# A change to a kernel

A Trainium2 kernel in raw Bass. Each change is traced through the code before it is run; then its result is given, and at the end why.

## The inputs

From the reference program:

~~~python
D_MODEL = 2048
BATCH = 1
SEQ = 256
DEPTH = 1
DEC_BATCH = 8
DEC_SEQ = 4
PAST_LEN = 1024
PAGE_SIZE = 128
MIX_W = D_MODEL
ATT_W = MIX_W // 2
POOL_W = MIX_W - ATT_W
ATT_HEAD_DIM = 128
ATT_HEADS = ATT_W // ATT_HEAD_DIM
POOL_WINDOWS = (2, 4, 8, 16)
POOL_GROUP_W = POOL_W // len(POOL_WINDOWS)
POOL_HIST = max(POOL_WINDOWS) - 1
IN_W = 3 * ATT_W + ATT_HEADS + POOL_W
Q_BLOCK = 128
PEER_HEADS = 8
PEER_NKEYS = 128
PEER_EXPERTS = PEER_NKEYS * PEER_NKEYS
PEER_TOPK = 16
PEER_QDIM = 256
PEER_HALF = PEER_QDIM // 2
PEER_BLOCK = 128
NORM_EPS = 1e-6
NEG_INF = -1e30
kernel_name = 'fox_pool_peer_hybrid_step'
~~~

The reference program's inputs, by name, type and shape:

~~~text
x_prompt: float32 [1, 256, 2048]
x_sample: float32 [8, 4, 2048]
c_prompt: float32 [1, 2048]
c_sample: float32 [8, 2048]
cache_k: float32 [1, 80, 128, 8, 128]
cache_v: float32 [1, 80, 128, 8, 128]
cache_logf: float32 [1, 80, 128, 8]
state_pool: float32 [1, 8, 15, 1024]
page_table: int32 [8, 8]
w_ada: float32 [1, 2048, 12288]
b_ada: float32 [1, 12288]
g_pre_mix: float32 [1, 2048]
g_post_mix: float32 [1, 2048]
g_pre_ffn: float32 [1, 2048]
g_post_ffn: float32 [1, 2048]
w_in: float32 [1, 2048, 4104]
b_f: float32 [1, 8]
w_pool: float32 [1, 4, 256, 256]
pool_scale: float32 [1, 1024]
w_out: float32 [1, 2048, 2048]
w_peer_q: float32 [1, 2048, 2048]
peer_subkeys: float32 [1, 8, 2, 128, 128]
peer_u: float32 [1, 16384, 2048]
peer_v: float32 [1, 16384, 2048]
~~~

## The kernel

This version passes the check below. Parts that the changes do not touch are left out, as marked.

~~~python
import numpy as np
import concourse.bass as bass
from concourse import mybir
F32 = mybir.dt.float32
U32 = mybir.dt.uint32
I32 = mybir.dt.int32
ALU = mybir.AluOpType
ACT = mybir.ActivationFunctionType
AX_X = mybir.AxisListType.X
P = 128
D = 2048
KC = D // P
NP_TOK, NB, NQ = 256, 8, 4
NS_TOK = NB * NQ
NT = NP_TOK + NS_TOK
NROW = 1 + NB
HEADS, HD = 8, 128
PAGES = 8
POOL_PAGES = 80
HIST = 15
WINDOWS = (2, 4, 8, 16)
SK = 128
TOPK = 16
SLOTS = 8
EPS = 1e-6
NEG = -1e30
LOWEST = -3.0e38
C_ID, C_ONE, C_NTRI, C_NONE, C_MASK, C_SUF = 0, 128, 256, 384, 512, 768
C_NT32, C_MNEW, C_IOTA, C_RC, C_PART, C_FOLD, C_END = 896, 928, 992, 1008, 1072, 1073, 1105
R_C, R_BADA, R_G, R_PS, R_BF, R_WF, R_END = 0, 144, 240, 304, 312, 320, 448
PHASES = [("ada01", 4, "AAAAAAAA"), ("p", 2, "WAWAWAWA"), ("q", 2, "WAWAWAWA"), ("kv0", 4, "WKKWKKAA"),
# ... lines 32 to 35 left out
class Phase:
    def __init__(self, rounds, kinds, used0, loads, gathers):
        self.rounds, self.kinds, self.used0 = rounds, kinds, used0
        self.gathers = [k in "KVUX" for k in kinds]
        self.inc = [32 if k in "KV" else 16 for k in kinds]
        self.base = [(gathers if g else loads)[r] for r, g in enumerate(self.gathers)]
def ring_plan():
    plan, used, loads, gathers = {}, 1, [0] * SLOTS, [0] * SLOTS
    for name, rounds, kinds in PHASES:
        ph = plan[name] = Phase(rounds, kinds, used, loads, gathers)
        for r in range(SLOTS):
            (gathers if ph.gathers[r] else loads)[r] += rounds * ph.inc[r]
        used += rounds
    return plan
PLAN = ring_plan()
class Order:
    def __init__(self, eng, sem):
        self.eng, self.sem, self.base, self.k = eng, sem, 0, 0
    def __call__(self, ins):
        self.k += 1
        ins.then_inc(self.sem, 1)
        self.eng.wait_ge(self.sem, self.base + self.k)
    def enter(self, i, per, first=0):
        self.start, self.per = self.base + self.k - first * per, per
        self.base, self.k = self.start + i * per, 0
    def leave(self, count):
        assert self.k == self.per, (self.k, self.per)
        self.base, self.k = self.start + count * self.per, 0
def build(nc, x_t, cst_in, prm_in, w_ada, w_in, w_out, w_pq, cache_k, cache_v, cache_f, pages_bc, pages_col,
          hist_in, sk_in, wpool_in, peer_u, peer_v, y_out, kv_out, lf_out, pool_out):
    sb = nc.alloc_sbuf_tensor
    ring = sb("ring", [P, SLOTS, D], F32)
# ... lines 68 to 73 left out
    cst = sb("cst", [P, C_END], F32)
# ... lines 75 to 84 left out
    PS = nc.alloc_psum_tensor("PS", [P, 8, 512], F32)
    psum_flat = PS[:, :, :].rearrange("p a b -> p (a b)")
    ident, ones = cst[:, C_ID:C_ID + P], cst[:, C_ONE:C_ONE + P]
    negtri, mask2 = cst[:, C_NTRI:C_NTRI + P], cst[:, C_MASK:C_MASK + 2 * P]
    suffix, fold = cst[:, C_SUF:C_SUF + P], cst[:, C_FOLD:C_FOLD + NS_TOK]
    negtri32 = cst[0:NS_TOK, C_NT32:C_NT32 + NS_TOK]
    masknew = cst[:, C_MNEW:C_MNEW + 64].rearrange("p (g j) -> p g j", g=2)
    cT = prm[:, R_C:R_C + KC * NROW].rearrange("p (k n) -> p k n", n=NROW)
    b_ada = prm[:, R_BADA:R_BADA + 6 * KC]
# ... lines 94 to 98 left out
    uF = uT[:, :, :].rearrange("p a b -> p (a b)")
    mF = mixT[:, :, :].rearrange("p a b -> p (a b)")
    vF = vnat[:, :, :].rearrange("p a b -> p (a b)")
    NA = 8 * (HIST + NP_TOK)
    NX = NA + 8 * NB * (HIST + NQ)
    def ext(prompt, sample):
        return (prompt.rearrange("p (c t) -> p c t", c=8), sample.rearrange("p (c b t) -> p c b t", c=8, b=NB))
    extA, extB = (ext(mF[:, n * NA:(n + 1) * NA], vF[:, n * (NX - NA):(n + 1) * (NX - NA)]) for n in range(2))
    pT = uT[:, 24:32, :]
    lfg = mF[0:64, 0:1024]
    lfp = mF[:, 1024:1536].rearrange("p (g h) -> p g h", h=HEADS)
    lfsuf = mF[:, 1536:2048].rearrange("p (g h) -> p g h", h=HEADS)
    bias = mF[:, 0:2048].rearrange("p (g n m) -> p g n m", g=2, n=PAGES)
    hist = uF[:, 4608:5568].rearrange("p (c b t) -> p c b t", c=8, b=NB)
    pool_st = uF[:, 5568:6648]
    wpool = vF[:, 0:2048].rearrange("p (g c d) -> p g c d", g=4, c=2)
    sqsum = hF[:, 0:NT]
    S_sb = [hF[:, 3400 + 256 * n:3656 + 256 * n] for n in range(4)]
    PT = [work[:, 5432 + 384 * n:5432 + 384 * (n + 1)] for n in range(2)]
    qz = work[:, 0:2048].rearrange("p (h b m) -> p h b m", b=NB, h=HEADS)
    Pnat = work[:, 3384:5432].rearrange("p (g n) -> p g n", g=2)
    Snew = work[:, 6200:6264].rearrange("p (g j) -> p g j", g=2)
    PnT = work[0:32, 6264:6520].rearrange("p (g m) -> p g m", g=2)
    lfrows = work[0:NS_TOK, 6520:6648]
    PTs = hF[:, 0:2048].rearrange("p (g n m) -> p g n m", g=2, n=PAGES)
    Og = work[:, 0:2048].rearrange("p (g n) -> p g n", g=2)
    h2n = uF[:, 0:3 * D].rearrange("p (t n) -> p t n", t=3)
    scr = uF[:, 6144:8192]
    act, gel, wgt = (uF[:, 8192 + n * P:8320 + n * P] for n in range(3))
    q2T = work[:, 0:KC * NT].rearrange("p (k t) -> p k t", k=KC)
    q2rep = work[:, KC * NT:KC * NT + D].rearrange("p (k t) -> p k t", k=KC)
    skT = vF[:, 0:D].rearrange("p (k n) -> p k n", k=KC)
    fT = hT
    v16 = mF[:, 0:256].rearrange("p (k n) -> p k n", n=TOPK)
    i16 = mF[:, 256:512].bitcast(U32).rearrange("p (k n) -> p k n", n=TOPK)
    i16f = mF[:, 512:768].rearrange("p (k n) -> p k n", n=TOPK)
    top = mF[:, 768:896].rearrange("p (h n) -> p h n", n=TOPK)
    sel, sela, selb = (mF[:, 896 + n * P:1024 + n * P].bitcast(U32).rearrange("p (h n) -> p h n", n=TOPK)
                       for n in range(3))
    saf, sbf, e1, e2 = (mF[:, 1280 + n * P:1408 + n * P].rearrange("p (h n) -> p h n", n=TOPK) for n in range(4))
    eidx = mF[:, 1792:1920]
    gate = mF[:, 1920:2048].rearrange("p (h n) -> p h n", n=TOPK)
    gsum = mF[:, 2048:2056]
    grec = mF[:, 2056:2064]
    gate2 = mF[:, 2064:2096]
    fsum = mF[:, 2096:2224]
    fsq = mF[:, 2304:4352]
    def sem(name):
        return nc.alloc_semaphore(name)
    landed = [sem(f"landed{n}") for n in range(SLOTS)]
    gathered = [sem(f"gathered{n}") for n in range(SLOTS)]
    used = [sem(f"used{n}") for n in range(SLOTS)]
    emptied = [sem(f"emptied{n}") for n in range(7)]
    (x_in, cst_ready, prm_ready, pages_in, hist_ready, wpool_ready, sk_ready, out_done) = map(sem, (
        "x_in", "cst_ready", "prm_ready", "pages_in", "hist_ready", "wpool_ready", "sk_ready", "out_done"))
    dve_own = sem("dve_own")
    sq_ready, ssq_done, var_ready, std_ready = map(sem, ("sq_ready", "ssq_done", "var_ready", "std_ready"))
    sqsum_ready, h2mul_ready, fsum_ready = sem("sqsum_ready"), sem("h2mul_ready"), sem("fsum_ready")
    biasT_done, bias_kept, k_kept = sem("biasT_done"), sem("bias_kept"), sem("k_kept")
    ada_summed, cstage_ready = sem("ada_summed"), sem("cstage_ready")
    silu_ready, adanat_kept, adaT_done, ada_kept = map(sem, ("silu_ready", "adanat_kept", "adaT_done", "ada_kept"))
    pgidx_ready, lfg_in, lfpT_done, lfp_kept, suf_done, suf_kept = map(sem, (
        "pgidx_ready", "lfg_in", "lfpT_done", "lfp_kept", "suf_done", "suf_kept"))
    h_ready, lf_done, lfabs_ready, lfexp_ready, lfu_ready, lfln_ready, lf_ready = map(sem, (
        "h_ready", "lf_done", "lfabs_ready", "lfexp_ready", "lfu_ready", "lfln_ready", "lf_ready"))
    kv_sent, pool_sent, pstage_ready = sem("kv_sent"), sem("pool_sent"), sem("pstage_ready")
    qz_ready, new_done, newmax_ready, negmax_ready, exp_ready = map(sem, (
        "qz_ready", "new_done", "newmax_ready", "negmax_ready", "exp_ready"))
    vnT_done, vn_kept, pooled_ready, pmap_done = map(sem, ("vnT_done", "vn_kept", "pooled_ready", "pmap_done"))
    fold_done, fold_kept = sem("fold_done"), sem("fold_kept")
    vn1_kept, a1_ready, hact_ready, zT_done, z_kept = map(sem, ("vn1_kept", "a1_ready", "hact_ready", "zT_done", "z_kept"))
    s_done, smax_ready, p_exp, p_ready, pT_done, pT_kept, att_done, att_kept = map(sem, (
        "s_done", "smax_ready", "p_exp", "p_ready", "pT_done", "pT_kept", "att_done", "att_kept"))
    psT_done, psT_kept, den_ready, og_kept, oT_done, oT_kept = map(sem, (
        "psT_done", "psT_kept", "den_ready", "og_kept", "oT_done", "oT_kept"))
    x1_ready, h2_ready, h2T_done, h2n_kept = map(sem, ("x1_ready", "h2_ready", "h2T_done", "h2n_kept"))
    sc_done, sc_read, gsub_ready, gexp_ready = map(sem, ("sc_done", "sc_read", "gsub_ready", "gexp_ready"))
    uidx_ready, act_ready, gelu_ready, f_ready, fT_done, fT_kept, y_ready = map(sem, (
        "uidx_ready", "act_ready", "gelu_ready", "f_ready", "fT_done", "fT_kept", "y_ready"))
    UNITS = 2 * HEADS
    OUT_FILLS = (15, 15, 6, 4)
    TILE_ROWS = (P, P, NS_TOK)
    TILE_COLS = [(0, P), (P, 2 * P), (2 * P, NT)]
    def arrived(eng, ph, r, i):
        eng.wait_ge((gathered if ph.gathers[r] else landed)[r], i * ph.inc[r] + (ph.base[r] + ph.inc[r]))
    block = nc.Block()
    blk = block.__enter__()
    @blk.sync
    def _(sp):
        for r in range(SLOTS):
            sp.sem_inc(used[r], 1)
        sp.dma_start(prm[:, :], prm_in).then_inc(prm_ready, 16)
        sp.dma_start(cst[:, :], cst_in).then_inc(cst_ready, 16)
        def stream(phase, tile_of, start=0, end=None):
            ph = PLAN[phase]
            with sp.Fori(start, end or ph.rounds) as i:
                for r in range(SLOTS):
                    if not ph.gathers[r]:
                        kind = ph.kinds[r]
                        sp.wait_ge(used[r], i + ph.used0)
                        sp.dma_start(ring[:, r, :], tile_of(kind, ph.kinds[:r].count(kind), i)).then_inc(landed[r], 16)
        stream("ada01", lambda kind, n, i: w_ada[i * SLOTS + n], 0, 1)
        sp.dma_start(xT[:, :, :], x_t).then_inc(x_in, 16)
        stream("ada01", lambda kind, n, i: w_ada[i * SLOTS + n], 1)
        sp.dma_start(hist[:, :, :, :], hist_in).then_inc(hist_ready, 16)
        stream("p", lambda kind, n, i: w_in[i * 4 + (24 + n)] if kind == "W" else w_ada[i * 4 + (2 * KC + n)])
        sp.wait_ge(lf_ready, 1)
        sp.dma_start(lf_out[0:2 * P].rearrange("(t p) h -> p t h", p=P), lfs[:, 5, 0:2, :]).then_inc(out_done, 16)
        sp.dma_start(lf_out[2 * P:NT], lfs[0:NS_TOK, 5, 2, :]).then_inc(out_done, 16)
        stream("q", lambda kind, n, i: w_in[i * 4 + n] if kind == "W" else w_ada[i * 4 + (2 * KC + 8 + n)])
        sp.wait_ge(pstage_ready, 1)
        sp.dma_start(pool_out, pool_st).then_inc(pool_sent, 16)
        stream("kv0", lambda kind, n, i: w_in[i * 2 + (8 + n)] if kind == "W" else w_ada[i * 2 + (4 * KC + n)])
        sp.wait_ge(pooled_ready, 1)
        sp.dma_start(wpool[:, :, :, :], wpool_in).then_inc(wpool_ready, 16)
        stream("kv1", lambda kind, n, i: w_in[i * 2 + (16 + n)] if kind == "W" else w_ada[i * 2 + (4 * KC + 8 + n)])
        for b in range(2):
            sp.wait_ge(emptied[b], 1 + OUT_FILLS[b])
        sp.wait_ge(used[1], PLAN["v"].used0 + 4)
        sp.dma_start(kv_out, uT[:, 8:24, :]).then_inc(kv_sent, 16)
        stream("out", lambda kind, n, i: w_out[i * 4 + n] if kind == "O" else w_ada[i * 4 + (3 * KC + n)])
        sp.wait_ge(used[0], PLAN["out"].used0 + 1)
        sp.dma_start(skT, sk_in).then_inc(sk_ready, 16)
        stream("ada5", lambda kind, n, i: w_ada[i * SLOTS + (5 * KC + n)])
        stream("pq0", lambda kind, n, i: w_pq[n])
        stream("pq1", lambda kind, n, i: w_pq[i * 3 + (4 + n)])
        for t, (c0, c1) in enumerate(TILE_COLS):
            sp.wait_ge(y_ready, t + 1)
            sp.dma_start(y_out[:, :, c0:c1], xT[:, :, c0:c1]).then_inc(out_done, 16)
# ... lines 228 to 231 left out
    def _(pool):
# ... lines 233 to 235 left out
        pool.indirect_dma_start(out=lfg, out_offset=None, in_=cache_f,
                                in_offset=bass.IndirectOffsetOnAxis(ap=pg_col[:, 0:1], axis=0)).then_inc(lfg_in, 16)
        def gather(phase, index, col0, table, per, first=0, end=None):
            ph = PLAN[phase]
            mine = [r for r in range(SLOTS) if ph.gathers[r]]
            width = D // per
            for i in range(first, end or ph.rounds):
                for n, r in enumerate(mine):
                    at = (i * len(mine) + n) * per + col0
                    pool.wait_ge(used[r], i + ph.used0)
                    for m in range(per):
                        pool.indirect_dma_start(
                            out=ring[:, r, width * m:width * (m + 1)], out_offset=None, in_=table,
                            in_offset=bass.IndirectOffsetOnAxis(ap=index[:, at + m:at + m + 1], axis=0),
                        ).then_inc(gathered[r], 16)
        pool.wait_ge(silu_ready, 1)
        ph = PLAN["q"]
        with pool.Fori(0, ph.rounds) as i:
            pool.wait_ge(used[7], i + ph.used0)
            nc.gpsimd.tensor_copy(cstage[:, :, :], cT[:, bass.ds(i * 4 + 8, 4), :]).then_inc(cstage_ready, 1)
        pool.wait_ge(pgidx_ready, 1)
        pg_rows = pg_i[:, :].bitcast(U32)
# ... lines 258 to 277 left out
    def _(a):
        fn = nc.scalar.activation
# ... lines 280 to 285 left out
        def root(n, c0=0, c1=NT):
            a.wait_ge(var_ready, n + 1)
            fn(rstd[:, c0:c1], rstd[:, c0:c1], ACT.Sqrt).then_inc(std_ready, 1)
        def keep_adanat(count, bank=7):
            a.wait_ge(ada_summed, count)
            fn(ada_nat[:, :], PS[:, bank, :], ACT.Copy).then_inc(adanat_kept, 1)
        keep_adanat(1)
        root(0)
# ... lines 294 to 298 left out
        a.wait_ge(zT_done, 1)
        fn(rstd[0:HEADS, :], PS[0:HEADS, 6, 0:NT], ACT.Copy).then_inc(z_kept, 1)
        a.wait_ge(lfabs_ready, 1)
        fn(lfs[:, 1], lfs[:, 1], ACT.Exp).then_inc(lfexp_ready, 1)
        a.wait_ge(lfu_ready, 1)
        fn(lfs[:, 3], lfs[:, 2], ACT.Ln).then_inc(lfln_ready, 1)
        def evacuate(phase, kind, chunk0, banks, one):
            ph = PLAN[phase]
            slots = [r for r in range(SLOTS) if ph.kinds[r] == kind]
            with a.Fori(0, ph.rounds) as i:
                for n, r in enumerate(slots):
                    a.wait_ge(used[r], i + (ph.used0 + 1))
                    bank = n % banks
                    one(i * len(slots) + (chunk0 + n), bank).then_inc(emptied[bank], 1)
        def keep_u(n, bank):
            return fn(uT[:, bass.ds(n, 1), :], PS[:, bank:bank + 1, 0:NT], ACT.Copy)
        def sampled_exp(g):
            a.wait_ge(negmax_ready, g + 1)
            fn(Pnat[:, g, :], Pnat[:, g, :], ACT.Exp, bias=mxs[:, 64 + g:65 + g],
               accum_out=mxs[:, 66 + g:67 + g]).then_inc(exp_ready, 1)
            fn(Snew[:, g, :], Snew[:, g, :], ACT.Exp, bias=mxs[:, 64 + g:65 + g],
               accum_out=mxs[:, 68 + g:69 + g]).then_inc(exp_ready, 1)
        def keep_psT(g):
            a.wait_ge(psT_done, g + 1)
            fn(PTs[:, g].rearrange("p (a b) m -> p a (b m)", a=2), PS[:, 2:4, :], ACT.Copy)
            fn(PnT[:, g, :], PS[0:32, 6, P * g:P * (g + 1)], ACT.Copy).then_inc(psT_kept, 1)
        evacuate("p", "W", 24, 4, keep_u)
        evacuate("q", "W", 0, 4, keep_u)
        keep_adanat(3)
        evacuate("kv0", "W", 8, 2, keep_u)
        for n in range(8):
            a.wait_ge(pmap_done, n + 1)
            fn(mixT[:, 8 + n, :], PS[:, n % 3, 0:NT], ACT.Copy,
               scale=prm[:, R_PS + n:R_PS + n + 1]).then_inc(emptied[n % 3], 1)
        sampled_exp(0)
        a.wait_ge(pool_sent, 16)
# ... lines 335 to 338 left out
        a.wait_ge(vnT_done, 2)
        fn(vnat[:, 1, :].rearrange("p (a b) -> p a b", a=2), PS[:, 4:6, :], ACT.Copy).then_inc(vn1_kept, 1)
        def keep_og(g):
            a.wait_ge(used[7], PLAN["v"].used0 + 2 * (g + 1))
            fn(Og[:, g, :].rearrange("p (a b) -> p a b", a=2), PS[:, 6:8, :], ACT.Copy,
               scale=mxs[:, 72 + g:73 + g]).then_inc(og_kept, 1)
        def keep_pT(h):
            a.wait_ge(pT_done, 2 * h + 2)
            if h >= 2:
                a.wait_ge(att_done, h - 1)
            fn(PT[h % 2], PS[:, 2 + h % 2, 0:384], ACT.Copy).then_inc(pT_kept, 1)
        def keep_att(h):
            a.wait_ge(att_done, h + 1)
            fn(mixT[:, h, 0:NP_TOK], PS[:, 4 + h % 2, 0:NP_TOK], ACT.Copy).then_inc(att_kept, 1)
        for u in range(UNITS + 5):
            if u < UNITS:
# ... lines 355 to 371 left out
        def keep_m(n, bank):
            keep_u(n, bank)
            return fn(uT[:, bass.ds(n + KC, 1), :], PS[:, bank:bank + 1, 0:NT], ACT.Square)
        evacuate("out", "O", 0, 4, keep_m)
        keep_adanat(5)
# ... lines 377 to 385 left out
            last.then_inc(h2_ready, 1)
        def keep_q(n, bank):
            fn(q2T[:, bass.ds(n, 1), :], PS[:, bank:bank + 1, 0:NT], ACT.Copy)
            return fn(q2rep[:, bass.ds(n, 1), :].rearrange("p o (r t) -> p (o r) t", r=4),
                      PS[:, bank:bank + 1, NP_TOK:NT].broadcast_to([P, 4, NS_TOK]), ACT.Copy)
        def keep_h2n(t):
            a.wait_ge(h2T_done, t + 1)
            rows = TILE_ROWS[t]
            for q in range(P // rows):
                last = fn(h2n[rows * q:rows * (q + 1), t, :].rearrange("p (a b) -> p a b", a=4),
                          PS[0:rows, 0:4, :], ACT.Copy)
            last.then_inc(h2n_kept, 1)
        for n in range(4):
            bank = 5 + n % 2
            a.wait_ge(used[n], PLAN["pq0"].used0 + 1)
            keep_q(n, bank).then_inc(emptied[bank], 1)
            if n == 1:
                keep_h2n(0)
        keep_adanat(6)
        evacuate("pq1", "Q", 4, 3, keep_q)
        keep_h2n(1)
        keep_h2n(2)
        def exp_gates(t):
            a.wait_ge(gsub_ready, t + 1)
            fn(gate, gate, ACT.Exp).then_inc(gexp_ready, 1)
        exp_gates(0)
        for t, (c0, c1) in enumerate(TILE_COLS):
            n = P if t < 2 else NS_TOK
            a.wait_ge(act_ready, t + 1)
            fn(gel[:, 0:n], act[:, 0:n], ACT.Gelu).then_inc(gelu_ready, 1)
            if t < 2:
                exp_gates(t + 1)
            n = c1 - c0
            kept, squares = fT[:, :, c0:c1], fsq[:, 0:KC * n].rearrange("p (k m) -> p k m", k=KC)
            if t < 2:
                src = psum_flat[:, 0:KC * n].rearrange("p (k m) -> p k m", k=KC)
            else:
                a.wait_ge(fold_done, 1)
                fn(ada_nat[:, :], PS[:, 0, :], ACT.Copy).then_inc(fold_kept, 1)
                src = PS[:, 1, :].rearrange("p (c j m) -> p j c m", c=4, j=4)
                kept, squares = (b.rearrange("p (j c) m -> p j c m", c=4) for b in (kept, squares))
            a.wait_ge(fT_done, t + 1)
            fn(kept, src, ACT.Copy)
            if t:
                a.wait_ge(fsum_ready, t)
            fn(squares, src, ACT.Square).then_inc(fT_kept, 1)
            root(3 + t, c0, c1)
    @blk.tensor
    def _(pe):
        mm = nc.tensor.matmul
        fills = [0] * 7
        def ada_edge(opening, bank=7):
            for j in range(4):
                last = mm(PS[32 * j:32 * j + NROW, bank, :], mask2[:, 0:NROW], cst[:, 0:512],
                          start=opening, stop=not opening, skip_group_check=True)
            if not opening:
                last.then_inc(ada_summed, 1)
        def ada_tile(ph, r, i, c_rows, bank=7):
            arrived(pe, ph, r, i)
            for j in range(4):
                last = mm(PS[32 * j:32 * j + NROW, bank, :], c_rows, ring[:, r, 512 * j:512 * (j + 1)],
                          start=False, stop=False, skip_group_check=True)
            last.then_inc(used[r], 1)
        def turn_ada(count, bank=7):
            pe.wait_ge(adanat_kept, count)
            for c in range(4):
                last = nc.tensor.transpose(PS[:, bank, P * c:P * c + P], ada_nat[:, P * c:P * c + P], ident)
            last.then_inc(adaT_done, 1)
        def log_forget_turn():
            pe.wait_ge(lfg_in, 16)
            for h in range(HEADS):
                last = nc.tensor.transpose(PS[:, 5, 64 * h:64 * h + 64], lfg[:, P * h:P * h + P], ident[0:64, 0:64])
            last.then_inc(lfpT_done, 1)
        def log_forget_sums():
            pe.wait_ge(lfp_kept, 1)
            mm(PS[:, 5, :], suffix, lfp, start=True, stop=False)
            mm(PS[:, 5, :], ones, lfsuf, start=False, stop=True).then_inc(suf_done, 1)
        def log_forget_rows():
            pe.wait_ge(suf_kept, 1)
            for g in range(2):
                for n in range(PAGES):
                    last = nc.tensor.transpose(PS[:, (0, 2)[g] + n // 4, P * (n % 4):P * (n % 4) + P],
                                               bias[:, g, n, :], ident)
            last.then_inc(biasT_done, 1)
        pe.wait_ge(cst_ready, 16)
        pe.wait_ge(silu_ready, 1)
        between = {(1, 2): log_forget_turn, (1, 6): log_forget_sums, (1, 10): log_forget_rows}
        ph = PLAN["ada01"]
        for piece in range(2):
            pe.wait_ge(ada_kept, piece + 1)
            ada_edge(True)
            for k in range(KC):
                ada_tile(ph, k % SLOTS, piece * 2 + k // SLOTS, cT[:, k, :])
                if (piece, k) in between:
                    between[piece, k]()
            ada_edge(False)
            turn_ada(piece + 1)
            if piece == 0:
# ... lines 484 to 497 left out
        def chunk(ph, r, i, bank, fill, src, groups_ready=None):
            pe.wait_ge(emptied[bank], fill)
            arrived(pe, ph, r, i)
            for k in range(KC):
                if groups_ready is not None and k % 4 == 0:
                    pe.wait_ge(groups_ready, k // 4 + 1)
                last = mm(PS[:, bank, 0:NT], ring[:, r, P * k:P * (k + 1)], src[:, k, :],
                          start=(k == 0), stop=(k == KC - 1))
            last.then_inc(used[r], 1)
        def four_and_four(phase, src, staged):
            ph = PLAN[phase]
            with pe.Fori(0, ph.rounds) as i:
                for r in range(SLOTS):
                    if r % 2 == 0:
                        chunk(ph, r, i, r // 2, i + (fills[r // 2] + 1), src)
                    else:
                        if r == 1:
                            pe.wait_ge(cstage_ready, i + (staged + 1))
                        ada_tile(ph, r, i, cstage[:, r // 2, :])
            for b in range(4):
                fills[b] += ph.rounds
        def k_slots(ph, g, i, pair, r):
            for m in (r, r + 1):
                arrived(pe, ph, m, i)
            for h in range(HEADS):
                for b in range(4):
                    at = P * h + 1024 * (b % 2)
                    last = mm(PS[32 * b:32 * b + 32, 4 + pair, 0:P], qz[:, h, 4 * g + b, :],
                              ring[:, r + b // 2, at:at + P],
                              start=(h == 0), stop=(h == HEADS - 1), skip_group_check=True)
                    if h == HEADS - 1 and b % 2:
                        last.then_inc(used[r + b // 2], 1)
        pe.wait_ge(bias_kept, 1)
        pe.wait_ge(ada_kept, 3)
# ... lines 532 to 575 left out
        def turn_sampled_p(g):
            for n in range(PAGES):
                nc.tensor.transpose(PS[:, 2 + n // 4, P * (n % 4):P * (n % 4) + P], Pnat[:, g, P * n:P * n + P], ident)
            nc.tensor.transpose(PS[0:32, 6, P * g:P * (g + 1)], Snew[:, g, :], ident).then_inc(psT_done, 1)
        pe.wait_ge(newmax_ready, 1)
        pe.wait_ge(exp_ready, 2)
# ... lines 582 to 594 left out
        def scores(u):
            h, qt = u // 2, u % 2
            mm(PS[:, qt, 0:P * (qt + 1)], uT[:, h, P * qt:P * qt + P], uT[:, 8 + h, 0:P * (qt + 1)],
               start=True, stop=False, skip_group_check=True)
            mm(PS[:, qt, 0:P * (qt + 1)], lfs[:, 5, 0, h:h + 1].broadcast_to([P, P]),
               cst[:, C_NTRI:C_NTRI + P * (qt + 1)], start=False, stop=False, skip_group_check=True)
            if qt:
                mm(PS[:, qt, P:2 * P], lfs[:, 5, 1, h:h + 1].broadcast_to([P, P]), negtri,
                   start=False, stop=False, skip_group_check=True)
            mm(PS[:, qt, P * qt:P * (qt + 1)], ident, mask2[:, P:2 * P],
               start=False, stop=True, skip_group_check=True).then_inc(s_done, 1)
        def turn_p(u):
            h, qt = u // 2, u % 2
            pe.wait_ge(p_ready, u + 1)
            if qt == 0 and h >= 2:
                pe.wait_ge(pT_kept, h - 1)
            if qt == 0:
                last = nc.tensor.transpose(PS[:, 2 + h % 2, 0:P], S_sb[u % 4][:, 0:P], ident)
            else:
                nc.tensor.transpose(PS[:, 2 + h % 2, P:2 * P], S_sb[u % 4][:, 0:P], ident)
                last = nc.tensor.transpose(PS[:, 2 + h % 2, 2 * P:3 * P], S_sb[u % 4][:, P:2 * P], ident)
            last.then_inc(pT_done, 1)
        def attend(h):
            pe.wait_ge(pT_kept, h + 1)
            if h >= 2:
                pe.wait_ge(att_kept, h - 1)
            bank = 4 + h % 2
            mm(PS[:, bank, 0:2 * P], vnat[:, 0, P * h:P * h + P], PT[h % 2][:, 0:2 * P],
               start=True, stop=False, skip_group_check=True)
            mm(PS[:, bank, P:2 * P], vnat[:, 1, P * h:P * h + P], PT[h % 2][:, 2 * P:3 * P],
               start=False, stop=True, skip_group_check=True).then_inc(att_done, 1)
        def sampled_page(n):
            g, page = divmod(n, PAGES)
# ... lines 628 to 635 left out
            for c in range(2):
                for b in range(4):
# ... lines 638 to 641 left out
                    if c and b % 2:
                        last.then_inc(used[r + b // 2], 1)
        pe.wait_ge(vn_kept, 1)
        scores(0)
# ... lines 646 to 664 left out
        for h in range(HEADS):
            for g in range(2):
                c0 = 256 * (h % 2) + P * g
                last = nc.tensor.transpose(PS[:, h // 2, c0:c0 + P], Og[:, g, P * h:P * h + P], ident)
        last.then_inc(oT_done, 1)
        pe.wait_ge(oT_kept, 1)
        ada_edge(True)
        assert tuple(fills[0:4]) == OUT_FILLS
        four_and_four("out", mixT, 12)
        ada_edge(False)
        pe.wait_ge(sqsum_ready, 1)
        mm(PS[:, 6, 0:NT], ones, sqsum, start=True, stop=True).then_inc(ssq_done, 1)
        turn_ada(5)
        ph = PLAN["ada5"]
        pe.wait_ge(ada_kept, 6)
        ada_edge(True)
        for k in range(KC):
            ada_tile(ph, k % SLOTS, k // SLOTS, cT[:, k, :])
            if 3 <= k < 7:
                pe.wait_ge(sq_ready, k - 1)
                for m in range(4 * (k - 3), 4 * (k - 2)):
                    last = mm(PS[:, 6, 0:NT], ones, hT[:, m, :], start=(m == 0), stop=(m == KC - 1))
                if k == 6:
                    last.then_inc(ssq_done, 1)
        ada_edge(False)
        def key_scores(t, h0=0, h1=HEADS):
            for k in range(2 * h0, 2 * h1):
                lhs = q2T[:, k, P * t:P * t + P] if t < 2 else q2rep[:, k, :]
                last = mm(PS[:, 4 + k // 4, P * (k % 4):P * (k % 4) + P], lhs, skT[:, k, :], start=True, stop=True)
            last.then_inc(sc_done, 1)
        def turn_h2(t):
            rows = TILE_ROWS[t]
            for k in range(KC):
                last = nc.tensor.transpose(PS[0:rows, k // 4, P * (k % 4):P * (k % 4) + P],
                                           hT[:, k, P * t:P * t + rows], ident)
            last.then_inc(h2T_done, 1)
        ph = PLAN["pq0"]
        pe.wait_ge(sk_ready, 16)
        for n in range(4):
            bank = 5 + n % 2
            chunk(ph, n, 0, bank, fills[bank] + 1, hT, h2_ready if n == 0 else None)
            fills[bank] += 1
            if n % 2:
                for b in (5, 6):
                    pe.wait_ge(emptied[b], fills[b] + 1)
                if n == 3:
                    pe.wait_ge(sc_read, 1)
                key_scores(0, n // 2, n // 2 + 1)
            if n == 1:
                for b in range(4):
                    pe.wait_ge(emptied[b], fills[b] + 1)
                turn_h2(0)
        turn_ada(6)
        pe.wait_ge(h2n_kept, 1)
        ph = PLAN["pq1"]
        for half in range(2):
            with pe.Fori(2 * half, 2 * half + 2) as i:
                for n in range(3):
                    chunk(ph, n, i, n, i + (fills[n] + 1), hT)
            for b in range(3):
                pe.wait_ge(emptied[b], fills[b] + 2 * half + 3)
            pe.wait_ge(sc_read, 2 + half)
            pe.wait_ge(ada_kept, 7)
            key_scores(0, 2 + 3 * half, 5 + 3 * half)
        for b in range(3):
            fills[b] += ph.rounds
        turn_h2(1)
        pe.wait_ge(h2n_kept, 2)
        turn_h2(2)
        pe.wait_ge(sc_read, 4)
        key_scores(1)
        for t, rows in enumerate(TILE_ROWS):
            pe.wait_ge(f_ready, t + 1)
            if t == 0:
                pe.wait_ge(h2n_kept, 3)
            if t < 2:
                for k in range(KC):
                    last = nc.tensor.transpose(psum_flat[:, rows * k:rows * (k + 1)],
                                               h2n[:, t, P * k:P * (k + 1)], ident)
            else:
                for j in range(4):
                    last = mm(PS[32 * j:32 * j + 32, 0, :], fold, h2n[:, t, 512 * j:512 * (j + 1)],
                              start=True, stop=True, skip_group_check=True)
                last.then_inc(fold_done, 1)
                pe.wait_ge(fold_kept, 1)
                for c in range(4):
                    last = nc.tensor.transpose(PS[:, 1, P * c:P * c + P], ada_nat[:, P * c:P * c + P], ident)
            last.then_inc(fT_done, 1)
            pe.wait_ge(fT_kept, t + 1)
            pe.wait_ge(fsum_ready, t + 1)
            mm(PS[:, 0, 0:rows], ones, fsum[:, 0:rows], start=True, stop=True).then_inc(ssq_done, 1)
            if t == 0:
                pe.wait_ge(sc_read, 5)
                key_scores(2)
    @blk.vector
    def _(dve):
        own = Order(dve, dve_own)
        v = nc.vector
        def norm(n, c0=0, c1=NT, bank=6, meanwhile=None):
            dve.wait_ge(ssq_done, n + 1)
            v.tensor_scalar(rstd[:, c0:c1], PS[:, bank, 0:c1 - c0], 1.0 / D, EPS, ALU.mult,
                            ALU.add).then_inc(var_ready, 1)
            if meanwhile:
                meanwhile()
            dve.wait_ge(std_ready, n + 1)
            own(v.reciprocal(rstd[:, c0:c1], rstd[:, c0:c1]))
        def rows9(a, n=NQ):
            return a[:, :, 1:NROW].unsqueeze(3).broadcast_to([P, KC, NB, n])
        def by_batch(a):
            return a.rearrange("p k (b i) -> p k b i", i=NQ)
        def add_gated(src, G, c0=0, c1=NT):
            c = min(c1, NP_TOK)
            if c > c0:
                for k in range(KC):
                    last = v.scalar_tensor_tensor(xT[:, k, c0:c], src[:, k, c0:c], G[:, k, 0:1], xT[:, k, c0:c],
                                                  ALU.mult, ALU.add)
            if c1 == NT:
                new = src[:, :, NP_TOK:NT]
                own(v.tensor_tensor(by_batch(new), by_batch(new), rows9(G), ALU.mult))
                last = v.tensor_tensor(xT[:, :, NP_TOK:NT], xT[:, :, NP_TOK:NT], new, ALU.add)
            return last
        def over_tokens(c0=0, c1=NT):
            return rstd[:, c0:c1].unsqueeze(1).broadcast_to([P, KC, c1 - c0])
        def keep_ada(count, n, bank=7):
            dve.wait_ge(adaT_done, count)
            return v.tensor_tensor(
                adaT[:, bass.ds(n * KC, KC), :].rearrange("p (j c) n -> p c j n", c=4),
                PS[:, bank, :].rearrange("p (c j n) -> p c j n", c=4, j=4)[:, :, :, 0:NROW],
                b_ada[:, bass.ds(n * KC, KC)].rearrange("p (j c) -> p c j", c=4).unsqueeze(3)
                .broadcast_to([P, 4, 4, NROW]), ALU.add).then_inc(ada_kept, 1)
        def gain(n):
            return gains[:, n, :].unsqueeze(2).broadcast_to([P, KC, NROW])
        def stage_c(phase, k0, n):
            ph = PLAN[phase]
            with dve.Fori(0, ph.rounds) as i:
                dve.wait_ge(used[7], i + ph.used0)
                v.tensor_copy(cstage[:, 0:n, :], cT[:, bass.ds(i * n + k0, n), :]).then_inc(cstage_ready, 1)
        v.memset(PS[:, 7, :], 0.0).then_inc(ada_kept, 1)
        dve.sem_inc(k_kept, 1)
        own(v.memset(lfs[:, 0], 0.0))
        dve.wait_ge(pages_in, 32)
        own(v.tensor_copy(mxs[:, 0:64], pg_i[:, :]))
        dve.wait_ge(cst_ready, 16)
        own(v.tensor_scalar(mxs[:, 0:64], mxs[:, 0:64], float(P), cst[:, C_PART:C_PART + 1], ALU.mult, ALU.add))
        v.tensor_copy(pg_i[:, :], mxs[:, 0:64]).then_inc(pgidx_ready, 1)
        dve.wait_ge(prm_ready, 16)
# ... lines 811 to 902 left out
        for g in range(2):
            ph = PLAN[f"kv{g}"]
            with dve.Fori(0, ph.rounds) as i:
                dve.wait_ge(used[7], i + ph.used0)
                v.tensor_copy(cstage[:, 0:2, :], cT[:, bass.ds(i * 2 + 8 * g, 2), :]).then_inc(cstage_ready, 1)
                dve.wait_ge(used[5], i + (ph.used0 + 1))
                at = work[:, bass.ds(i * 256 + (3384 + 1024 * g), 256)].rearrange("p (a b) -> p a b", a=2)
                v.tensor_tensor(at, PS[:, 4:6, 0:P], at, ALU.add).then_inc(k_kept, 1)
# ... lines 911 to 927 left out
        def before_exp(u):
            dve.wait_ge(s_done, u + 1)
            own(v.tensor_reduce(mxs[:, 32 + u:33 + u], PS[:, u % 2, 0:P * (1 + u % 2)], AX_X, ALU.max))
            v.tensor_scalar(mxs[:, u:u + 1], mxs[:, 32 + u:33 + u], -1.0, None, ALU.mult).then_inc(smax_ready, 1)
        def after_exp(u):
            buf = S_sb[u % 4][:, 0:P * (1 + u % 2)]
            dve.wait_ge(p_exp, u + 1)
            own(v.reciprocal(mxs[:, 48 + u:49 + u], mxs[:, 16 + u:17 + u]))
            v.tensor_scalar(buf, buf, mxs[:, 48 + u:49 + u], None, ALU.mult).then_inc(p_ready, 1)
# ... lines 937 to 957 left out
        ph = PLAN["out"]
        with dve.Fori(0, ph.rounds) as i:
            own.enter(i, 4)
            dve.wait_ge(used[7], i + ph.used0)
            v.tensor_copy(cstage[:, :, :], cT[:, bass.ds(i * 4, 4), :]).then_inc(cstage_ready, 1)
            for n in range(4):
                dve.wait_ge(emptied[n], i + (OUT_FILLS[n] + 2))
# ... lines 965 to 990 left out
        def choose(t, h0=0, h1=HEADS):
# ... lines 992 to 1040 left out
            ms = slice(TOPK * h0, TOPK * h1)
            iota = cst[:, C_IOTA:C_IOTA + TOPK].unsqueeze(1).broadcast_to([P, TOPK * nh, TOPK])
            hit = scr.rearrange("p (m j) -> p m j", j=TOPK)[:, ms]
            hit4 = scr.rearrange("p (h m j) -> p h m j", h=HEADS, j=TOPK)[:, hs]
            keys = i16f.rearrange("p (h c) n -> p h c n", c=2)
            for c, (which, dst) in enumerate(((saf, e1), (sbf, e2))):
                own(v.tensor_tensor(hit, which.rearrange("p h n -> p (h n)")[:, ms].unsqueeze(2)
                                    .broadcast_to([P, TOPK * nh, TOPK]), iota, ALU.is_equal))
# ... lines 1049 to 1055 left out
            if t < 2:
                v.tensor_copy(uidx[:, t, ms], eidx[:, ms]).then_inc(uidx_ready, 1)
            else:
                for q in range(4):
                    rows = slice(32 * q, 32 * q + 32)
# ... lines 1061 to 1064 left out
            own(v.tensor_tensor(gate, top, top[:, :, 0:1].broadcast_to([P, HEADS, TOPK]), ALU.subtract))
            dve.sem_inc(gsub_ready, 1)
            yield
        def gates(t):
            dve.wait_ge(gexp_ready, t + 1)
            own(v.tensor_reduce(gsum, gate, AX_X, ALU.add))
            own(v.reciprocal(grec, gsum))
            own(v.tensor_tensor(gate, gate, grec.unsqueeze(2).broadcast_to([P, HEADS, TOPK]), ALU.mult))
            if t == 2:
                flat = gate.rearrange("p h n -> p (h n)")
                for q in range(4):
                    rows = slice(32 * q, 32 * q + 32)
                    last = v.tensor_copy(gate2[rows, :], flat[rows, 32 * q:32 * q + 32])
                own(last)
        def finish(t):
            c0, c1 = TILE_COLS[t]
            dve.wait_ge(fT_kept, t + 1)
            own(v.tensor_reduce(fsum[:, 0:c1 - c0], fsq[:, 0:KC * (c1 - c0)].rearrange("p (k m) -> p m k", k=KC),
                                AX_X, ALU.add))
            dve.sem_inc(fsum_ready, 1)
            yield
            norm(3 + t, c0, c1, bank=0)
            own(v.tensor_tensor(fT[:, :, c0:c1], fT[:, :, c0:c1], over_tokens(c0, c1), ALU.mult))
            yield
            add_gated(fT, G2, c0, c1).then_inc(y_ready, 1)
            yield
        def expert_products(t, phase, col0, i0, i1):
            ph = PLAN[phase]
            slots = [r for r in range(SLOTS) if ph.kinds[r] == "U"]
            with dve.Fori(i0, i1) as i:
                for n, r in enumerate(slots):
                    arrived(dve, ph, r, i)
                    v.scalar_tensor_tensor(
                        ring[:, r, :], ring[:, r, :], 1.0, h2n[:, t, :], ALU.mult, ALU.mult,
                        accum_out=act[:, bass.ds(i * len(slots) + (col0 + n), 1)]).then_inc(used[r], 1)
        def expert_sums(t, i0, i1):
            ph = PLAN[f"x{t}"]
            with dve.Fori(i0, i1) as i:
                for r in range(SLOTS):
                    arrived(dve, ph, r, i)
                    acc = fsq if r % 2 else h2n[:, t, :]
                    dve.wait_ge(used[(r - 2) % SLOTS], i + (ph.used0 + (1 if r >= 2 else 0)))
                    v.scalar_tensor_tensor(acc, ring[:, r, :], wgt[:, bass.ds(i * SLOTS + r, 1)],
                                           acc, ALU.mult, ALU.add).then_inc(used[r], 1)
        def spread(step, rounds, parts):
            n = len(parts) + 1
            at = 0
            for m in range(n):
                to = rounds * (m + 1) // n
                if to > at:
                    step(at, to)
                at = to
                if m < n - 1:
                    next(parts[m])
        for _ in choose(0, 0, 1):
            pass
        for t in range(3):
            if t == 0:
                dve.wait_ge(h2n_kept, 1)
                expert_products(0, "pq0", 0, 0, 1)
                for _ in choose(0, 1, 2):
                    pass
                keep_ada(6, 5)
                dve.wait_ge(ada_kept, 7)
                own(v.tensor_tensor(G2, G2, gain(3), ALU.mult))
                expert_products(0, "pq1", 4, 0, 2)
                middle, rest = choose(0, 2, 5), choose(0, 5, 8)
                for i, parts in ((2, 2), (3, 3)):
                    for _ in range(parts):
                        next(middle)
                    expert_products(0, "pq1", 4, i, i + 1)
                for _ in middle:
                    pass
                expert_products(0, "u0a", 24, 0, 1)
                spread(lambda i0, i1: expert_products(0, "u0a", 24, 1 + i0, 1 + i1), 6, [rest] * 7)
                last_phase = PLAN["u0b"]
                expert_products(0, "u0b", 80, 0, last_phase.rounds)
            else:
                last_phase = PLAN[f"u{t}"]
                spread(lambda i0, i1: expert_products(t, f"u{t}", 0, i0, i1), last_phase.rounds, [finish(t - 1)] * 3)
            dve.wait_ge(used[7], last_phase.used0 + last_phase.rounds)
            dve.sem_inc(act_ready, 1)
            gates(t)
            v.memset(h2n[:, t, :], 0.0)
            own(v.memset(fsq, 0.0))
            dve.wait_ge(gelu_ready, t + 1)
            n = P if t < 2 else NS_TOK
            own(v.tensor_tensor(wgt[:, 0:n], gate.rearrange("p h n -> p (h n)") if t < 2 else gate2, gel[:, 0:n],
                                ALU.mult))
            spread(lambda i0, i1: expert_sums(t, i0, i1), PLAN[f"x{t}"].rounds, [choose(t + 1)] * 7 if t < 2 else [])
            for r in (6, 7):
                dve.wait_ge(used[r], PLAN[f"x{t}"].used0 + PLAN[f"x{t}"].rounds)
            own(v.tensor_tensor(h2n[:, t, :], h2n[:, t, :], fsq, ALU.add))
            dve.sem_inc(f_ready, 1)
        for _ in finish(2):
            pass
    block.__exit__(None, None, None)
def constants():
    c = np.zeros((P, C_END), np.float32)
    i = np.arange(P)
    c[:, C_ID:C_ID + P] = np.eye(P)
    c[:, C_ONE:C_ONE + P] = 1.0
    c[:, C_NTRI:C_NTRI + P] = -(i[:, None] <= i[None, :]).astype(np.float32)
    c[:, C_NONE:C_NONE + P] = -1.0
    c[:, C_MASK + P:C_MASK + 2 * P] = np.where(i[None, :] > i[:, None], NEG, 0.0)
    c[:, C_SUF:C_SUF + P] = i[:, None] > i[None, :]
    j = np.arange(NS_TOK)
    same = (j[:, None] // NQ) == (j[None, :] // NQ)
    c[0:NS_TOK, C_NT32:C_NT32 + NS_TOK] = -(same & (j[:, None] <= j[None, :])).astype(np.float32)
    row_b, row_q = i // (HEADS * NQ), i % NQ
    for g in range(2):
        seen = (j[None, :] // NQ == 4 * g + row_b[:, None]) & (j[None, :] % NQ <= row_q[:, None])
        c[:, C_MNEW + NS_TOK * g:C_MNEW + NS_TOK * (g + 1)] = np.where(seen, 0.0, NEG)
    c[:, C_FOLD:C_FOLD + NS_TOK] = (i[:, None] % NS_TOK) == j[None, :]
    c[:, C_IOTA:C_IOTA + TOPK] = np.arange(TOPK)
    for g, w in enumerate(WINDOWS):
        c[:, C_RC + 16 * g:C_RC + 16 * g + 16] = 1.0 / np.minimum(np.arange(16) + 1, w)
    c[:, C_PART] = i
    return c
def kernel(x_prompt, x_sample, c_prompt, c_sample, cache_k, cache_v, cache_logf, state_pool, page_table,
           w_ada, b_ada, g_pre_mix, g_post_mix, g_pre_ffn, g_post_ffn, w_in, b_f, w_pool, pool_scale,
           w_out, w_peer_q, peer_subkeys, peer_u, peer_v):
    from concourse import bacc
    from concourse.bass_utils import run_bass_kernel_spmd
    def arr(a):
        return np.ascontiguousarray(np.asarray(a))
    def cols(a):
        return arr(a).reshape(-1, P, a.shape[1]).transpose(1, 0, 2)
    def tiles(w):
        w = arr(w)
        return arr(w.reshape(KC, P, -1, P).transpose(2, 1, 0, 3).reshape(-1, P, D))
# ... lines 1196 to 1230 left out
    args = {n: nc.dram_tensor(n, a.shape, mybir.dt.from_np(a.dtype), kind="ExternalInput").ap()
            for n, a in arrays.items()}
    args.update({n: nc.dram_tensor(n, s, F32, kind="ExternalOutput").ap() for n, s in outs.items()})
# ... lines 1234 to 1248 left out
~~~

## The check

Each version is built for the chip and then run in the instruction-level simulator with its race detector on. The run must end, and the outputs must be finite and agree with the reference within bounds. A version can fail by a data race, a semaphore race, a deadlock, NaN or inf, wrong values, a read of memory that it has not written, or a refusal by the build. The simulator fills memory that was never written with NaN and refuses most reads of bytes that still belong to an earlier tile.

## Change 1, to the kernel above

~~~diff
--- before.py
+++ after.py
@@ -143,6 +143,7 @@
     gate2 = mF[:, 2064:2096]
     fsum = mF[:, 2096:2224]
     fsq = mF[:, 2304:4352]
+    spread_w = [mF[:, 4352 + P * n:4352 + P * (n + 1)] for n in range(2)]
     def sem(name):
         return nc.alloc_semaphore(name)
     landed = [sem(f"landed{n}") for n in range(SLOTS)]
@@ -175,7 +176,9 @@
     sc_done, sc_read, gsub_ready, gexp_ready = map(sem, ("sc_done", "sc_read", "gsub_ready", "gexp_ready"))
     uidx_ready, act_ready, gelu_ready, f_ready, fT_done, fT_kept, y_ready = map(sem, (
         "uidx_ready", "act_ready", "gelu_ready", "f_ready", "fT_done", "fT_kept", "y_ready"))
+    wgt_ready, spread_ready = sem("wgt_ready"), sem("spread_ready")
     UNITS = 2 * HEADS
+    PE_SLOTS = (3, 7)
     OUT_FILLS = (15, 15, 6, 4)
     TILE_ROWS = (P, P, NS_TOK)
     TILE_COLS = [(0, P), (P, 2 * P), (2 * P, NT)]
@@ -413,6 +416,13 @@
             n = P if t < 2 else NS_TOK
             a.wait_ge(act_ready, t + 1)
             fn(gel[:, 0:n], act[:, 0:n], ACT.Gelu).then_inc(gelu_ready, 1)
+            ph = PLAN[f"x{t}"]
+            a.wait_ge(wgt_ready, t + 1)
+            with a.Fori(0, ph.rounds) as i:
+                for m, r in enumerate(PE_SLOTS):
+                    a.wait_ge(used[r], i + ph.used0)
+                    fn(spread_w[m], ident, ACT.Copy,
+                       scale=wgt[:, bass.ds(i * SLOTS + r, 1)]).then_inc(spread_ready, 1)
             if t < 2:
                 exp_gates(t + 1)
             n = c1 - c0
@@ -733,10 +743,27 @@
         turn_h2(2)
         pe.wait_ge(sc_read, 4)
         key_scores(1)
+        def sum_edge(opening):
+            for c in range(4):
+                mm(PS[:, c, :], cst[:, C_MASK:C_MASK + P], cst[:, 0:512], start=opening, stop=not opening,
+                   skip_group_check=True)
+        spread_before = 0
         for t, rows in enumerate(TILE_ROWS):
-            pe.wait_ge(f_ready, t + 1)
+            ph = PLAN[f"x{t}"]
             if t == 0:
                 pe.wait_ge(h2n_kept, 3)
+            sum_edge(True)
+            with pe.Fori(0, ph.rounds) as i:
+                for m, r in enumerate(PE_SLOTS):
+                    pe.wait_ge(spread_ready, i * 2 + (spread_before + m + 1))
+                    arrived(pe, ph, r, i)
+                    for c in range(4):
+                        last = mm(PS[:, c, :], spread_w[m], ring[:, r, 512 * c:512 * (c + 1)],
+                                  start=False, stop=False, skip_group_check=True)
+                    last.then_inc(used[r], 1)
+            spread_before += 2 * ph.rounds
+            sum_edge(False)
+            pe.wait_ge(f_ready, t + 1)
             if t < 2:
                 for k in range(KC):
                     last = nc.tensor.transpose(psum_flat[:, rows * k:rows * (k + 1)],
@@ -1100,10 +1127,11 @@
         def expert_sums(t, i0, i1):
             ph = PLAN[f"x{t}"]
             with dve.Fori(i0, i1) as i:
-                for r in range(SLOTS):
+                mine = [r for r in range(SLOTS) if r not in PE_SLOTS]
+                for n, r in enumerate(mine):
                     arrived(dve, ph, r, i)
-                    acc = fsq if r % 2 else h2n[:, t, :]
-                    dve.wait_ge(used[(r - 2) % SLOTS], i + (ph.used0 + (1 if r >= 2 else 0)))
+                    acc = fsq if n % 2 else h2n[:, t, :]
+                    dve.wait_ge(used[mine[n - 2]], i + (ph.used0 + (1 if n >= 2 else 0)))
                     v.scalar_tensor_tensor(acc, ring[:, r, :], wgt[:, bass.ds(i * SLOTS + r, 1)],
                                            acc, ALU.mult, ALU.add).then_inc(used[r], 1)
         def spread(step, rounds, parts):
@@ -1151,10 +1179,12 @@
             n = P if t < 2 else NS_TOK
             own(v.tensor_tensor(wgt[:, 0:n], gate.rearrange("p h n -> p (h n)") if t < 2 else gate2, gel[:, 0:n],
                                 ALU.mult))
+            dve.sem_inc(wgt_ready, 1)
             spread(lambda i0, i1: expert_sums(t, i0, i1), PLAN[f"x{t}"].rounds, [choose(t + 1)] * 7 if t < 2 else [])
-            for r in (6, 7):
+            for r in (5, 6, 7):
                 dve.wait_ge(used[r], PLAN[f"x{t}"].used0 + PLAN[f"x{t}"].rounds)
             own(v.tensor_tensor(h2n[:, t, :], h2n[:, t, :], fsq, ALU.add))
+            own(v.tensor_tensor(h2n[:, t, :], h2n[:, t, :], psum_flat[:, 0:D], ALU.add))
             dve.sem_inc(f_ready, 1)
         for _ in finish(2):
             pass
~~~

### Trace

1. Hunks, in order.
 - `spread_w`: two [128,128] views, `mF` columns 4352:4480 and 4480:4608.
 - New semaphores `wgt_ready`, `spread_ready`; `PE_SLOTS = (3, 7)`.
 - ScalarE: after the Gelu, a loop per round writes `spread_w[m]` as `ident` scaled by a column of `wgt`, and increments `spread_ready`.
 - TensorE: `sum_edge(True)`, a loop of four matmuls per slot into banks 0 to 3 (incrementing `used[3]` or `used[7]`), `sum_edge(False)`; the `f_ready` wait moves below all of this.
 - VectorE `expert_sums`: slots 0, 1, 2, 4, 5, 6 only; the accumulator wait uses `mine`.
 - VectorE tail: `wgt_ready` increment, waits on `used[5]`, `used[6]`, `used[7]`, and a new add of `psum_flat[:, 0:D]` into `h2n`.

2. Space and overlap of `spread_w`. The tokens are NT = 288 and `mixT` is indexed over 16 chunks, so `mF` has 4608 columns, and 4352 + 256 = 4608. `fsq = mF[:, 2304:4352]` ends where `spread_w[0]` begins. `fsum` and `gate2` lie below. The last earlier reader of `mixT` there is `four_and_four("out", mixT, 12)`, which precedes the whole expert part through `used`. No clash appears.

3. Operands. Is each new instruction legal? The ScalarE Copy goes SBUF to SBUF with a per-partition [128,1] scale, a form already used by `keep_og`; the scale here sits at a loop-dependent column, as VectorE already does with `wgt`. Matmuls are 512 fp32 columns, one bank each. The new `tensor_tensor` has one SBUF and one PSUM input, within the one-PSUM-input limit. The opening edge multiplies `cst[:, C_MASK:C_MASK+P]`; `constants` fills only `C_MASK + P` onward, so the left operand is all zero, and `cst[:, 0:512]` is finite. It writes zeros and sets the written bits on 128 partitions. The later `start=False` matmuls accumulate properly.

4. VectorE order in `expert_sums`. `mine = [0,1,2,4,5,6]`. For n=0, i=0: `mine[-2]` is 5, wait `used[5] >= used0`, the state after the previous phase. For n=1: `mine[-1]` is 6. For n=2: `mine[0]` = 0, wait `used0 + 1`, the previous writer of `h2n`. For n=5: `mine[3]` = 4, the previous writer of `fsq`. For a middle round i=5, n=0 waits `used[5] >= used0 + 5`, which the n=4 instruction of round 4 supplies. Both chains are intact, and the final waits on 5 and 6 cover the last `h2n` and `fsq` writes.

5. ScalarE to TensorE hand-off. Can `spread_w[m]` be overwritten while a matmul reads it? Round i waits `used[r] >= i + used0`, meaning i rounds of the x phase have been consumed. For i=0 nothing of this tile is pending; for i=1, slot 3, the value `used0 + 1` comes only from the last of TensorE's four matmuls of round 0. TensorE waits for counts 1, 2 in round 0, then 3, 4; after 16 rounds (128 columns over 8 slots) `spread_before` is 32, matching ScalarE's total. `wgt` is ready through `own` and then `wgt_ready`. Its rewrite for the next tile follows VectorE's wait on the final `used[7]`, which follows ScalarE's last read. This holds.

6. Is there a cycle? TensorE in x0 needs ScalarE's spreads, which need `wgt_ready`, which VectorE gives before `expert_sums(0)`. VectorE also runs `choose(1)` there, which needs `key_scores(1)`, issued before the tile loop. ScalarE reaches `exp_gates(1)` after its loop; VectorE needs `gexp_ready` 2 only in `gates(1)`. For tile 1, `choose(2)` needs `key_scores(2)`, issued at the end of TensorE's t=0 body after `sc_read` 5, given by `choose(1)` within x0. Parts of `choose` are left out; the printed order shows no cycle. The pool engine waits on `used[3]` and `used[7]` as before, now met by TensorE.

7. Entry of banks 0 to 3 at t=0. Earlier contents are `turn_h2(2)`, read by `keep_h2n(2)`. The wait `pe.wait_ge(h2n_kept, 3)` stands before `sum_edge(True)`, so that entry is covered.

8. Exit of banks 0 to 3 at t=0. What orders VectorE's read of `psum_flat[:, 0:D]` after TensorE's last write? VectorE waits `used[7] >= used0 + rounds`. That count comes from `last.then_inc(used[r], 1)` inside the loop. After the loop TensorE still issues `sum_edge(False)`: four matmuls into `PS[:, c, :]`, c = 0 to 3, `start=False, stop=True`, and no increment on any of them. The next TensorE instruction is `pe.wait_ge(f_ready, t + 1)`, which VectorE satisfies only after the read. So nothing links the four closing writes to VectorE's read.

9. Could the intervening VectorE add of `fsq` serve as an order? It takes time, over 2 µs for 2048 fp32 elements, but carries no dependence on TensorE. The closing edge adds zeros, so values may survive; the accesses still touch all four banks on all partitions with no semaphore between them. The Trainium skill's PSUM page says a TensorE write and a VectorE read on one bank and quadrant at once raise a collision, and asks for semaphore guarding by bank. This is an unordered pair at the first tile.

10. Entry of bank 0 at t=1. The moved wait formerly stood before any tile-1 PSUM write. At the end of t=0 TensorE issues `mm(PS[:, 0, 0:rows], ones, fsum...)` with `ssq_done`, then waits `sc_read` 5, already given during x0, issues `key_scores(2)` into banks 4 to 7, and goes straight to `sum_edge(True)`. The reader of the sum is `norm(3, c0, c1, bank=0)` in `finish(0)`. In VectorE's tile-1 `spread`, the first part gives `fsum_ready`, then another quarter of `expert_products` runs, and only then does `norm` read `PS[:, 0, 0:128]`. No wait puts `sum_edge(True)` after that read.

11. Effect of step 10: the opening edge clears bank 0 to zeros, most likely long before `norm` reads it, so `rstd` would become 1/sqrt(1e-6) = 1000 and the first tile's output would be wrong as well. For a detector it is again a TensorE write and a VectorE read of bank 0 with no order between them. The same pattern repeats at t=2 with `norm(4)`.

12. Ranking. The first to be met is the `sum_edge(False)` writes against the `psum_flat` read in tile 0; the bank 0 overwrite before `norm(3)` comes second and is unordered too. Wrong values would be a consequence of the second, later than the race report. The forecast is a data race on PSUM.

Verdict before the run: it fails with a data race (chance of passing: 3 in 100).

### Result

The version failed with a data race.

~~~text
PsumBankConflict: PSUM bank conflict (core 0): DVE READ(PS) and the earlier PE WRITE(PS) both use PSUM bank 0, partitions 0-31, and nothing orders them: the earlier instruction is PE instruction #2615 and engine DVE is only synchronized with PE instructions through #2614.
Prior Instruction I-5850 :  PE Matmult out=[dt.float32@PS_set:[[4096, 128], [1, 512]]] in=[dt.float32@cst_set:[[1105, 128], [1, 512]], dt.float32@cst_set+512:[[1105, 128], [1, 128]]] start_tensor_calc=False stop_tensor_calc=True tile_size=(128, 128) tile_position=(0, 0) 
Current Instruction I-7968 : DVE TensorTensor wait:S[dve_own]>=203 out=[dt.float32@uT_set:[[9216, 128], [1, 2048]]] in=[dt.float32@uT_set:[[9216, 128], [1, 2048]], dt.float32@PS_set:[[4096, 128], [1, 2048]]] op=AluOpType.add  update:S[dve_own]++1
~~~

## Trying a fix

Step 8 found it: PE #2615 (I-5850) is bank 0's closing write; DVE I-7968 is the `psum_flat` add, ordered only through #2614, the loop's last matmul. The closing edge needs a counted increment. Step 10's bank 0 overwrite needs a `var_ready` wait.

~~~diff
--- before.py
+++ after.py
@@ -177,5 +177,5 @@
     uidx_ready, act_ready, gelu_ready, f_ready, fT_done, fT_kept, y_ready = map(sem, (
         "uidx_ready", "act_ready", "gelu_ready", "f_ready", "fT_done", "fT_kept", "y_ready"))
-    wgt_ready, spread_ready = sem("wgt_ready"), sem("spread_ready")
+    wgt_ready, spread_ready, sums_done = sem("wgt_ready"), sem("spread_ready"), sem("sums_done")
     UNITS = 2 * HEADS
     PE_SLOTS = (3, 7)
@@ -746,6 +746,8 @@
         def sum_edge(opening):
             for c in range(4):
-                mm(PS[:, c, :], cst[:, C_MASK:C_MASK + P], cst[:, 0:512], start=opening, stop=not opening,
-                   skip_group_check=True)
+                last = mm(PS[:, c, :], cst[:, C_MASK:C_MASK + P], cst[:, 0:512], start=opening, stop=not opening,
+                          skip_group_check=True)
+            if not opening:
+                last.then_inc(sums_done, 1)
         spread_before = 0
         for t, rows in enumerate(TILE_ROWS):
@@ -753,4 +755,6 @@
             if t == 0:
                 pe.wait_ge(h2n_kept, 3)
+            if t:
+                pe.wait_ge(var_ready, t + 3)
             sum_edge(True)
             with pe.Fori(0, ph.rounds) as i:
@@ -1185,4 +1189,5 @@
                 dve.wait_ge(used[r], PLAN[f"x{t}"].used0 + PLAN[f"x{t}"].rounds)
             own(v.tensor_tensor(h2n[:, t, :], h2n[:, t, :], fsq, ALU.add))
+            dve.wait_ge(sums_done, t + 1)
             own(v.tensor_tensor(h2n[:, t, :], h2n[:, t, :], psum_flat[:, 0:D], ALU.add))
             dve.sem_inc(f_ready, 1)
~~~

Matmuls complete in order, so `sums_done` at t + 1 covers all four closing writes before the add. `norm(2 + t)` raises `var_ready` to t + 3 after reading bank 0; it runs in `finish(t - 1)`, before `expert_sums(t)`, so the new TensorE wait closes no visible cycle. Neither semaphore can run ahead, since the next increment needs TensorE to pass its wait. One semaphore is added. A slip in left-out parts of `choose` remains the main risk. Chance of passing: 88 in 100.

The patched version passed the check.

The run confirms that the patched version passes; it was not run on a chip. The patch cures both pairs: `sums_done` orders the add after the closing edge, `var_ready` the opening edge after `norm`. No run tested either hunk alone. The wait on `used[7]` is now redundant. TensorE can no longer open tiles 1 and 2 early; by the printed code, a first `spread_ready` wait above `sum_edge(True)` would also serve (not run).

## Why change 1 failed

The rule comes from the message: a VectorE read and a TensorE write of one PSUM bank in the same quadrant (here bank 0, partitions 0-31) need an order, and a count reached before the last write gives none for that write. Before change 1 the expert sums wrote no PSUM, and `pe.wait_ge(f_ready, t + 1)` stood ahead of the first PSUM write in each pass of TensorE's tile loop. On a chip, timing may hide this pair, so its harm is unclear (not run).

The trace in hindsight. Step 8 decided it, and it holds: the closing edge carried no increment of its own. In step 3, `keep_og` is a precedent only for the [128,1] scale: it reads PSUM, not SBUF. Nothing turned on that.

Steps 10 and 11 named a second fault, the opening edge against `norm` in tiles 1 and 2. No message reached it, so no run shows it failing; the patched version closes it with `pe.wait_ge(var_ready, t + 3)`. Step 6 rested partly on lines of `choose` that are left out; the patched version's pass supports its finding of no cycle.

To carry over. When an accumulation moves to TensorE, check that the reader is ordered after the last matmul that writes the banks, closing ones included; a ring-slot increment before that matmul does not order it. When a wait moves below new PSUM writes, look for the earlier reader it protected.
